# A change to a kernel

A Trainium2 kernel in Tile. Each change is traced through the code before it is run; then its result is given, and at the end why.

## The inputs

From the reference program:

~~~python
D_MODEL = 1024
BATCH = 1
SEQ = 256
DEPTH = 1
CHUNK = 64
EXPAND = 2
E_A = EXPAND * D_MODEL // 2
E_B = EXPAND * D_MODEL // 2
A_GROUPS = 8
A_BLOCK = 128
B_GROUPS = 8
CONV_WIDTH = 31
PLE_DIM = 256
NORM_EPS = 1e-6
LN_EPS = 1e-5
N_IN = 3 * E_A + 3 * E_B + 2 * D_MODEL
SPLIT_IDX = [E_A, 2 * E_A, 3 * E_A, 3 * E_A + E_B, 3 * E_A + 2 * E_B,
             3 * E_A + 3 * E_B, 3 * E_A + 3 * E_B + D_MODEL]
HEAD_DIM = 64
N_HEADS_A = 8
N_HEADS_B = 8
D_A = N_HEADS_A * HEAD_DIM
D_B = N_HEADS_B * HEAD_DIM
N_IDX_HEADS = 8
IDX_DIM = 64
D_RNN = 512
N_RNN_BLOCKS = 8
RNN_BLOCK = D_RNN // N_RNN_BLOCKS
CONV_WIDTH_2 = 4
LRU_C = 8.0
D_FF = 4 * D_MODEL
MOBA_BLOCK = 256
MOBA_TOPK = 3
DSA_MAX_TOPK = 256
Q_BLOCK = 128
N_BUCKETS = 32
MAX_DISTANCE = 128
N_BRANCHES = 3
N_ATTN_HEADS = N_HEADS_A + N_HEADS_B
EPS = 1e-6
NEG = -1e30
D_IN = sum(IN_SPLITS)
IN_OFFSETS = tuple(int(o) for o in np.cumsum(IN_SPLITS)[:-1])
_drawn_inputs = setup_inputs
def setup_inputs(seed=0):
    out = dict(first_inputs(seed))
    for name, value in second_inputs(seed + 1).items():
        if name != "x":
            out[name + "_2"] = value
    return out
def setup_inputs(seed=0):
    import zlib
    import numpy as np
    out = dict(_drawn_inputs(seed))
    spreads = {}
    factors = {'b_in': 3.315,
     'a_ln_g': 3.936,
     'a_ln_b': 6.404,
     'b_conv_b': 4.24,
     'b_gn_g': 3.392,
     'b_gn_b': 6.577,
     'ple_norm_g': 9.977,
     'b_r_2': 8.0,
     'b_i_2': 7.289,
     'a_bs': 2.895}
    for name, (base, spread) in spreads.items():
        noise = np.random.default_rng([zlib.crc32(name.encode()), seed]).standard_normal(out[name].shape)
        drawn = base * np.exp(spread * noise) if base else spread * noise
        out[name] = __import__('jax').numpy.asarray(drawn.astype(out[name].dtype))
    for name, factor in factors.items():
        out[name] = (out[name] * factor).astype(out[name].dtype)
    return out
~~~

## The kernel

This version passes the check below. Parts that the changes do not touch are left out, as marked.

~~~python
import math
from collections import deque
import numpy as np
import concourse.bass as bass
import concourse.tile as tile
from concourse import mybir
from concourse.masks import make_identity
from concourse._compat import with_exitstack
F32 = mybir.dt.float32
F32R = mybir.dt.float32r
AF = mybir.ActivationFunctionType
ALU = mybir.AluOpType
# ... lines 13 to 16 left out
S = 256
D = 1024
NEG = -1e30
GONE = -3e38
TAPS = 31
SCALAR_TAPS = 24
NF = 383
VEC = {}
_n = 0
for _name, _c in (
    ("norm_g", 8), ("lam", 4), ("b_in", 64), ("conv_w", TAPS * 8), ("conv_b", 8), ("gn_g", 8), ("gn_b", 8),
    ("ple_g", 8), ("final_g", 8), ("mix_g", 8), ("conv_w2", 16), ("conv_b2", 4), ("b_r", 4), ("b_i", 4),
    ("mlp_g", 8),
):
    VEC[_name] = _n
    _n += _c
NVEC = _n
NVEC0 = VEC["b_in"]
LOADS, SPLITS = 4, 4
AHEAD = 0.8
SLACK = 1.0
FIRST = 1.0
WARM = 9
HEAD = 'x0 x1 w0 x2 x3 s0 w1 x4 x5 x6 x7 w2 s1 w3'.split()
SPLIT2 = (0,)
LEAD = 2
FULL = ()
class Landed:
    def __init__(self):
        self.writes, self.reads, self.tags, self.before = {}, {}, {}, {}
    @staticmethod
    def span(ap):
        dims = [tuple(d) for d in ap.ap]
        lo = ap.offset % dims[0][0] if dims[0][0] > 0 else ap.offset
# ... lines 51 to 57 stand in the diff
        name = ap.tensor.name
        t = self.latest(self.reads.get(name, ()), *self.span(ap), unit)
        old = self.before.get(name)
        if old:
            t = max([t] + [self.latest(log.get(old, ()), 0, 1 << 30, unit) for log in (self.writes, self.reads)])
        return t
    def put(self, ap, t, unit):
        lo, hi = self.span(ap)
        w = self.writes.setdefault(ap.tensor.name, [])
        w[:] = [e for e in w if not (lo <= e[0] and e[1] <= hi)] + [(lo, hi, t, unit)]
    def read(self, ap, t, unit):
        lo, hi = self.span(ap)
        r = self.reads.setdefault(ap.tensor.name, [])
        r[:] = [e for e in r if not (lo <= e[0] and e[1] <= hi and e[3] is unit)] + [(lo, hi, t, unit)]
    def pool(self, pool, bufs):
        def tile(shape, dtype, tag, name, **k):
            t = pool.tile(shape, dtype, tag=tag, name=name, **k)
            old = self.tags.setdefault((id(pool), tag), [])
            n = k.get("bufs", bufs)
            if len(old) >= n:
                self.before[t.tensor.name] = old[-n]
            old.append(t.tensor.name)
# ... lines 80 to 87 stand in the diff
            aps = [v for v in (*a, *k.values()) if isinstance(v, bass.AP)]
            outs = [k["out"] if "out" in k else a[0]] + [v for n, v in k.items() if n == "accum_out"]
            begin = max([self.now] + [self.landed.at(v, self) for v in aps] + [self.landed.idle(o, self) for o in outs])
            self.now = begin + self.price(name, a, k, outs[0], aps)
            for v in aps:
                self.landed.read(v, self.now + 0.15, self)
            for o in outs:
                self.landed.put(o, self.now + self.lag, self)
            return op(*a, **k)
        return call
def _size(ap):
    n = 1
    for _, c in list(ap.ap)[1:]:
        n *= c
    return n
def _in_psum(ap):
    return ap.space == PSUM
def price_pe(name, a, k, out, aps):
    n = _size(out)
    if name == "transpose":
        return 0.107
    if a[2].dtype == F32R:
        return n / 2400 + 0.002
    return 4 * max(n, 128) / 2400
def price_dve(name, a, k, out, aps):
    n = max(_size(v) for v in aps)
    if name == "reciprocal":
        return 0.07 + n / 120
    if name in ("tensor_scalar", "tensor_copy"):
        two = not any(_in_psum(v) for v in aps)
        return 0.067 + n / (1920 if two else 960) + 0.06 * any(isinstance(v, bass.AP) for v in a[2:4])
# ... lines 119 to 129 left out
            t += 1.3
        return t
def price_pool(name, a, k, out, aps):
    if name == "memset":
        return 0.05 + _size(out) / 1150
    return 1.05 if name == "dma_start" else 0.3 + _size(out) * 0.165
def price_dma(name, a, k, out, aps):
    return 0.05 + _size(out) * 512 / 360e3
class Group:
    def __init__(self, w, nh, x, evac, cols=512, tok=False, pre=None, full=False):
        self.w, self.nh, self.x, self.evac = w, nh, x, evac
        self.cols, self.tok, self.pre, self.full = cols, tok, pre, full
        self.nk = 1024 // cols
class Chain:
    def __init__(self, rank, steps, after, ready):
        self.rank, self.steps, self.after, self.ready = rank, deque(steps), list(after), ready
        self.first = True
@with_exitstack
def tile_kernel(ctx, tc, xT, pT, vec, rows, ws, relx, onehot, wri, w_in, w_pa, w_pb, w_out,
                w_gate, w_ple, w_in2, w_kw, w_pa2, w_pb2, w_pc2, w_o, w_up, w_down, out):
    nc = tc.nc
    ctx.enter_context(tc.manual_schedule())
    cst = ctx.enter_context(tc.tile_pool(name="cst", bufs=1))
    raws = ctx.enter_context(tc.tile_pool(name="raws", bufs=4))
    wsp = ctx.enter_context(tc.tile_pool(name="wsp", bufs=5))
    act = ctx.enter_context(tc.tile_pool(name="act", bufs=23))
    tmp = ctx.enter_context(tc.tile_pool(name="tmp", bufs=4))
    psa = ctx.enter_context(tc.tile_pool(name="psa", bufs=4, space=PSUM))
    psx = ctx.enter_context(tc.tile_pool(name="psx", bufs=4, space=PSUM))
    scr = ctx.enter_context(tc.tile_pool(name="scr", bufs=1, space=DRAM))
    landed = Landed()
# ... lines 161 to 170 stand in the diff
    def side(steps, after=(), rank=SIDE, ready=0.0):
        c = Chain(rank, [(*s, {})[:3] for s in steps], after, ready)
        k = len(chains)
        while k and chains[k - 1].rank > rank:
            k -= 1
        chains.insert(k, c)
        return c
    def start_of(c):
        unit, _, slots = c.steps[0]
        for d in c.after:
            if d.steps:
                return None
            c.ready = max(c.ready, d.ready + (FIRST if unit is PE and c.first else 0.0))
        if any(free[k] < n for k, n in slots.items() if n > 0):
            return None
        return max(c.ready, unit.now)
    def poll(till=0.0):
        now = max(PE.now, till)
        k = 0
        while k < len(chains):
            c = chains[k]
            unit, fn, slots = c.steps[0]
            t = start_of(c)
            if t is not None and (t <= now if unit is PE else c.ready <= max(now, unit.now) and unit.now <= now + AHEAD):
                for s, n in slots.items():
                    free[s] -= max(n, 0)
                fn()
                for s, n in slots.items():
                    free[s] -= min(n, 0)
                c.steps.popleft()
                c.first = False
                c.ready = unit.now + unit.lag
                if c.steps and c.steps[0][0] is PE:
# ... lines 204 to 217 left out
    def finish(wanted):
        wanted = [c for c in wanted if c.steps]
        till = 0.0
        while wanted:
# ... lines 222 to 225 left out
            if wanted:
                times = [t for t in map(start_of, chains) if t is not None]
                assert times, "side work is stuck"
                till = max(PE.now, till + 0.05, min(times))
    class Operand:
        def __init__(self, name, n=2):
            self.H, self.L = ([h4(f"{name}{p}{j}", F32R) for j in range(n)] for p in "HL")
            self.made = {}
# ... lines 234 to 240 left out
        def split(self, c, n, src):
            return [(A, lambda: copy(self.high(c, n), src)), (V, lambda: sub_low(self.low(c, n), src, self.high(c, n)))]
        def split_scaled(self, c, src, g):
# ... lines 244 to 246 left out
            return [(A, lambda: copy(self.high(c), src, g)), (V, low)]
# ... lines 248 to 253 left out
    def h4(name, dt=F32):
        return act([P, 4, S], dt, tag="h4", name=name)
    def two(name, dt=F32):
        return [h4(f"{name}{j}", dt) for j in range(2)]
    def t2(name, tag="t2", bufs=3):
        return tmp([P, 512], F32, tag=tag, name=name, bufs=bufs)
    def t1(name):
        return tmp([P, S], F32, tag="t1", name=name, bufs=1)
# ... lines 262 to 264 left out
        return tmp([P, n], F32, tag=f"s{n}", name=name, bufs=6)
    def aux(name):
        return psx([P, 512], F32, tag="aux", name=name)
    def flat(t, i):
        return t[:, 2 * i:2 * i + 2].rearrange("p a b -> p (a b)")
    def copy(o, i, scale=1.0):
        A.activation(o, i, AF.Copy, scale=scale)
# ... lines 272 to 275 left out
    def add(o, a, b):
        V.tensor_tensor(o, a, b, ALU.add)
    def rsqrt_cols(o, ps, n, scale, eps):
        V.tensor_scalar(o, ps, scale, eps, op0=ALU.mult, op1=ALU.add)
# ... lines 280 to 283 left out
    def token_squares(src, sums, b, name, after, keep=None, ready=0.0):
        for m in range(2):
# ... lines 286 to 290 left out
            def square(m=m, st=st):
                if keep is not None:
                    copy(keep[m][:, b * 512:(b + 1) * 512], st["p"])
                A.activation(t2("tsq"), st["p"], AF.Square, accum_out=sums[:, m, b:b + 1])
# ... lines 295 to 297 left out
    E = {}
    raw, wh, wl, made, halves = {}, {}, {}, {}, []
    def load(i, parts=1):
        if i < len(halves):
# ... lines 302 to 304 left out
            for k in range(parts):
                SYNC.dma_start(raw[i][:, k * n:(k + 1) * n], g.w[hb, :, k * n:(k + 1) * n])
    def split(i, parts=1):
        if i < len(halves) and not halves[i][0].full:
# ... lines 309 to 313 left out
            for k in range(parts):
                a, h, lo = (t[:, k * n:(k + 1) * n] for t in (r, wh[i], wl[i]))
                made[i].append(side([(A, lambda h=h, a=a: copy(h, a)), (V, lambda lo=lo, a=a, h=h: sub_low(lo, a, h))],
                                    rank=SPLIT, ready=landed.at(a, A)))
# ... lines 318 to 328 left out
    def col(name, c):
        return vt[:, VEC[name] + c:VEC[name] + c + 1]
    rowt = {}
    def row(name, i, a=0, n=D):
        if name not in rowt:
            rowt[name] = h4(name).rearrange("p a b -> p (a b)")
        SYNC.dma_start(rowt[name][:, a:a + n],
# ... lines 336 to 343 left out
    def scaled(name, gain, c, op, after=(), rank=EVAC, ready=0.0):
        op.put(c, 1, side(op.split_scaled(c, chunk(c), gain(c)), after, rank, ready))
    def spread_rows(name, r, n, after, rank=SOON, keep=True):
        st = {}
# ... lines 348 to 350 left out
        def s3():
            E[name] = t2(name, "rows", 1)
            copy(E[name][:, :n * S], st["p"][:, :n * S])
        return side([(PE, s2, {"aux": 1})] + ([(A, s3, {"aux": -1})] if keep else []), after, rank)
    def normed(name, gain, rows, after, rank=SOON, lead=0, slots={}):
# ... lines 356 to 367 left out
    def head():
        xg = E["xg"] = Operand("xg")
        st = {"p": aux("x0")}
        for _ in range(WARM):
            PE.matmul(st["p"][:, P:S], ones, ones, start=True, stop=True)
        SYNC.dma_start(x[0][:, 0:2], xT[0][:, 0:2])
        SYNC.dma_start(vt[:, :NVEC0], vec[:, :NVEC0])
        load(0, 2)
        SYNC.dma_start(x[0][:, 2:4], xT[0][:, 2:4])
        load(1)
        SYNC.dma_start(x[1], xT[1])
# ... lines 379 to 381 left out
        SYNC.dma_start(vt[:, NVEC0:], vec[:, NVEC0:])
# ... lines 383 to 394 left out
        def square(m):
            A.activation(t2("tsq"), st[m], AF.Square, accum_out=cols[:, m:m + 1])
# ... lines 397 to 399 left out
        free["aux"] -= 1
        for item in HEAD:
            kind, k = item[0], int(item[1])
            if kind == "x":
                scaled("xg", lambda c: col("norm_g", c), k, xg, rank=SPLIT, ready=landed.at(chunk(k), A))
            elif kind == "w":
                split(k, 2 if k in SPLIT2 else 1)
            elif k == 0:
                s0 = side([(A, lambda: A.activation(sq, x[0], AF.Square)), (V, lambda: halve(512)),
                           (V, lambda: halve(256)), (PE, total)], (), SPLIT, landed.at(x[0], A))
                turns = [side([(PE, lambda m=m: turn(m), {"aux": 1})], (), SPLIT, landed.at(x[1], PE))
# ... lines 411 to 420 left out
        E["xn"] = normed("xn", lambda c: col("norm_g", c), lambda: E["R1"][:, :S], [R1], URGENT,
# ... lines 422 to 426 left out
    def evac_v(hf):
        def f(ps, m):
# ... lines 429 to 454 left out
            if hf == 1 and m == 1:
                E["ws"] = h4("wst").rearrange("p a (b c) -> p (a b) c", b=2)
                SYNC.dma_start(E["ws"], ws)
                G.memset(E["ws"][64:128, :, 0:64], 0.0)
                row("abs", 3)
            return ev
        return f
    XN = lambda: E["xn"]
    plan.append(Group(w_in[0], 4, lambda: E["xg"], evac_v(0), tok=True))
    cv = []
    gn_done = [None] * 4
    def evac_ab(j):
        def f(ps, i):
            if i == 0:
                if j == 0:
                    cv.extend(two("cv"))
                return None
            sg = t2("sg").rearrange("p (a b) -> p a b", a=2)
            h, c0 = hpad[j // 2], 2 * (j % 2)
            acc = cv[j // 2][:, c0:c0 + 2]
            def gate(e):
                A.activation(sg[:, e], ps[1][:, e * S:(e + 1) * S], AF.Sigmoid, bias=col("b_in", 16 + 2 * j + e))
            def enter(e):
                V.scalar_tensor_tensor(h[:, c0 + e, 30:286], ps[0][:, e * S:(e + 1) * S],
                                       col("b_in", 8 + 2 * j + e), sg[:, e], op0=ALU.add, op1=ALU.mult)
            def first_tap(e):
                c = 2 * j + e
                A.activation(acc[:, e], h[:, c0 + e, 0:S], AF.Identity, bias=col("conv_b", c),
                             scale=col("conv_w", c))
            def tap(e, k):
                V.scalar_tensor_tensor(acc[:, e], h[:, c0 + e, k:k + S], col("conv_w", 8 * k + 2 * j + e),
                                       acc[:, e], op0=ALU.mult, op1=ALU.add)
            ev = side([(A, lambda: gate(0)), (A, lambda: gate(1)), (V, lambda: enter(0)), (V, lambda: enter(1))],
                      (), EVAC, PE.now + PE.lag)
# ... lines 489 to 505 stand in the diff
        st = {}
        a = acc.rearrange("p a b -> p (a b)")
        def s1():
            st["p"] = aux(f"gn{j}")
# ... lines 510 to 516 stand in the diff
            st["s"] = aux(f"gs{j}")
            for i in range(4):
                PE.matmul(st["s"][:, i:i + 1], st["q"][:, i * P:(i + 1) * P], ones[:, 0:1], start=True, stop=True)
        def s4():
            st["r"] = small("gnr", 4)
            V.tensor_scalar(st["r"], st["s"][:, :4], 1.0 / P, 1e-5, op0=ALU.mult, op1=ALU.add)
        def s4b():
            G.tensor_tensor(st["r"], st["r"], negh, ALU.pow)
        def s6():
            st["b"] = aux(f"gb{j}")
            spread(st["b"], st["r"], 4)
        def s7():
            mul(a, a, st["b"])
        return [(PE, s1, {"aux": 1, "gn": 1}), (A, s2, {"aux": -1}), (PE, s3, {"aux": 1}), (V, s4, {"aux": -1}),
                (G, s4b), (PE, s6, {"aux": 1}), (V, s7, {"aux": -1, "gn": -1})]
    for j in range(4):
        plan.append(Group(w_in[2 + j], 4, XN, evac_ab(j)))
    plan.append(Group(w_in[1], 4, XN, evac_v(1), tok=True))
    def evac_act(key, func, bcol, then=None):
        def mk(j):
            def f(ps, i):
                if i == 0:
                    E[key, j] = h4(f"{key}{j}")
                def act_(e):
                    A.activation(E[key, j][:, 2 * i + e], ps[i][:, e * S:(e + 1) * S], func,
                                 bias=col("b_in", bcol + 4 * j + 2 * i + e))
                ev = side([(A, lambda: act_(0)), (A, lambda: act_(1))], (), EVAC, PE.now + PE.lag)
                if then:
                    then(2 * j + i, ev)
                return ev
            return f
        return mk
    def gated(q, ev):
        j, k = divmod(2 * q, 4)
        st = {}
        u, z = E["u", j][:, k:k + 2], E["za", j][:, k:k + 2]
        def s1():
            st["p"] = aux(f"mx{q}")
            for i in range(2):
                for m in range(2):
                    PE.matmul(st["p"][:, i * S + m * P:i * S + (m + 1) * P],
# ... lines 558 to 568 left out
    def branch_b(q, ev):
# ... lines 570 to 572 left out
        def silu(e):
            A.activation(h[:, k + e], h[:, k + e], AF.Silu, bias=col("gn_b", 2 * q + e), scale=col("gn_g", 2 * q + e))
        if q == 0:
            E["yb"] = Operand("yb")
        E["yb"].put(2 * q, 2, side([(A, lambda: silu(0)), (A, lambda: silu(1)),
                                    (V, lambda: mul(h2, h2, E["zb", j][:, k:k + 2]))] + E["yb"].split(2 * q, 2, h2),
                                   [ev, gn_done[q]]))
# ... lines 580 to 583 left out
    ):
        ev_ = evac_act(key, func, bcol, then)
        for j in range(2):
            plan.append(Group(w_in[first + j], 4, XN, ev_(j), full=first + j in FULL))
        first += 2
    def evac_pa(j):
        def f(ps, i):
            if i == 0:
                E["mg", j] = h4(f"mg{j}")
            return side([(V, lambda: mul(flat(E["mg", j], i), ps[i], flat(E["sga", j], i)))], (), EVAC,
                        PE.now + PE.lag)
        return f
    def pre_pa():
        t = h4("pt")
        SYNC.dma_start(t[:, :2], pT)
        E["p"] = Operand("p", 1)
        E["p"].put(0, 2, side(E["p"].split(0, 2, t[:, :2]), (), SOON, landed.at(t[:, :2], A)))
        prep_bias()
    for j in range(2):
        plan.append(Group(w_pa[j], 4, lambda: E["ya"], evac_pa(j), pre=None if j else pre_pa))
    def evac_ple(j):
        def f(ps, i):
            if i == 0:
                E["px", j] = h4(f"px{j}")
            return side([(A, lambda: copy(flat(E["px", j], i), ps[i]))], (), EVAC, PE.now + PE.lag)
        return f
    for j in range(2):
        plan.append(Group(w_ple[j], 1, lambda: E["p"], evac_ple(j)))
    def merge(op, ps, i, j, t, gate):
# ... lines 613 to 616 left out
        ch = side(steps, (), EVAC, PE.now + PE.lag)
# ... lines 618 to 620 left out
    def evac_pb(j):
        def f(ps, i):
            if i == 0 and j == 0:
                E["m"] = Operand("m")
            return merge(E["m"], ps, i, j, flat(E["mg", j], i), flat(E["sgb", j], i))
        return f
    for j in range(2):
        plan.append(Group(w_pb[j], 4, lambda: E["yb"], evac_pb(j)))
    def residual(key, gain, ps, j, i, steps, keep=None, then=None):
# ... lines 630 to 633 left out
        ev = side(steps + [(V, lambda: add(flat(x[j], i), ps[i], flat(x[j], i)))], (), EVAC, PE.now + PE.lag)
        E[key, "a"].append(ev)
# ... lines 636 to 647 left out
    def evac_out(j):
        def f(ps, i):
            ev = residual("x1", lambda c: col("ple_g", c), ps, j, i, [])
            if j == 1 and i == 1:
                c = side([(V, lambda: mean_squares("x1", r2c)), (G, root(r2c, 2))], E["x1", "c"], SOON)
                E["R2c"] = spread_rows("R2", r2c, 1, [c])
            return ev
        return f
    for j in range(2):
        plan.append(Group(w_out[j], 4, lambda: E["m"], evac_out(j)))
    fgm = cst.tile([P, 8], F32, name="fgm")
    rr = cst.tile([P, 4], F32, name="rr")
    r3 = cst.tile([P, 2], F32, name="r3")
    def evac_gate(j):
        def f(ps, i):
            c0 = 4 * j + 2 * i
            if c0 == 0:
                mul(fgm, vt[:, VEC["final_g"]:VEC["final_g"] + 8], vt[:, VEC["mix_g"]:VEC["mix_g"] + 8])
                E["x2"] = Operand("x2")
                E["sqb"] = h4("sqb")
                E["x2", "s"] = small("x2", 4).rearrange("p (a b) -> p a b", a=2)
                E["x2", "c"], E["x2", "a"], E["x2", "q"] = [], [], []
            t = t2("gt", "gt", 2)
            t3 = t.rearrange("p (a b) -> p a b", a=2)
            xx = flat(x[j], i)
            def norm():
                mul(t3, ps[i].rearrange("p (a b) -> p a b", a=2), E["R2"][:, None, :S].to_broadcast([P, 2, S]))
            ev = side([(V, norm), (A, lambda: A.activation(t, t, AF.Sigmoid)),
                       (V, lambda: mul(t, t, flat(E["px", j], i))), (V, lambda: add(xx, xx, t))],
                      [E["R2c"]], EVAC, PE.now + PE.lag)
            for e in range(2):
# ... lines 679 to 685 stand in the diff
            def total():
                if c0:
                    add(flat(E["sqb"], 0), flat(E["sqb"], 0), st["q"])
            E["x2", "q"].append(side([(A, square, {"pr": 1}), (V, total, {"pr": -1})], [ev] + E["x2", "q"], SOON))
            E["x2", "a"].append(ev)
            if i == 1:
                E["x2", "c"] += token_squares(x, E["x2", "s"], j, "x2", E["x2", "a"][-2:])
            if i == 1 and j == 1:
                norm_in2()
            return ev
        return f
    for j in range(2):
        plan.append(Group(w_gate[j], 4, lambda: E["x1"], evac_gate(j)))
    def norm_in2():
        st = {}
        sqb = E["sqb"]
        def s2():
            st["p"] = aux("ss3")
            for m in range(2):
                PE.matmul(st["p"][:, m:m + 1], sqb[:, 2, m * P:(m + 1) * P], ones[:, 0:1], start=True, stop=True)
        def s3():
            mul(r3, rr[:, 0:2], rr[:, 0:2])
            mul(r3, r3, st["p"][:, 0:2])
            V.tensor_scalar(r3, r3, 1.0 / D, 1e-6, op0=ALU.mult, op1=ALU.add)
        def keep(c):
            V.scalar_tensor_tensor(chunk(c), chunk(c), col("final_g", c), E["R3"][:, :S], op0=ALU.mult, op1=ALU.mult)
        a = side([(V, lambda: add(sqb[:, 2], sqb[:, 0], sqb[:, 1])), (PE, s2, {"aux": 1})], E["x2", "q"], SOON)
        b = side([(V, lambda: mean_squares("x2", rr[:, 0:2])), (G, root(rr[:, 0:2], 2))], E["x2", "c"], SOON)
        E["rho"] = side([(V, s3, {"aux": -1}), (G, root(r3, 2)), (V, lambda: mul(rr[:, 2:4], r3, rr[:, 0:2]))],
                        [a, b], SOON)
        R3 = spread_rows("R3", rr, 2, [E["rho"]])
        E["xn2"] = normed("xn2", lambda c: fgm[:, c:c + 1], lambda: E["R3"][:, S:], [R3])
        E["x3"] = side([(V, lambda c=c: keep(c)) for c in range(8)], list(E["xn2"].made.values()))
    def prep_bias():
        st = {}
# ... lines 721 to 727 left out
        def s2():
            fs = t2("fs")
            copy(fs[:16, :384], st["p"][:16, :384])
            E["bsc"] = scr.tile([16, P, NF], F32, name="bsc")
            nc.gpsimd.dma_start(E["bsc"], fs[:16, None, :NF].to_broadcast([16, P, NF]))
        E["fs"] = side([(PE, s1, {"aux": 1}), (A, s2, {"aux": -1})], ready=PE.now + 8)
    def load_bias():
        sc = E["bsc"]
        for b in range(4):
            E["bias", b] = h4(f"bias{b}")
            nc.gpsimd.dma_start(E["bias", b], bass.AP(tensor=sc.tensor, offset=sc.offset + 4 * b * P * NF + 127,
                                                      ap=[[NF - 1, P], [P * NF, 4], [1, S]]))
# ... lines 740 to 774 left out
    def evac_val(b):
        def f(ps, m):
# ... lines 777 to 783 left out
            return side([(A, lambda: copy(t[:, m * 512:(m + 1) * 512], ps[m], rr[:, 2 + m:3 + m]))], [E["rho"]], EVAC,
                        PE.now + PE.lag)
        return f
    for b in range(2):
        plan.append(Group(w_in2[b], 4, lambda: E["x2"], evac_val(b), tok=True))
    XN2 = lambda: E["xn2"]
    def evac_xc(ps, i):
# ... lines 791 to 795 left out
        t, acc = E["xcp"], E["xcv"]
        def begin(c):
            A.activation(acc[:, c], t[:, c, 0:S], AF.Identity, bias=col("conv_b2", c), scale=col("conv_w2", c))
        def tap(c, k):
            V.scalar_tensor_tensor(acc[:, c], t[:, c, k:k + S], col("conv_w2", 4 * k + c), acc[:, c],
                                   op0=ALU.mult, op1=ALU.add)
        ev = side([(A, lambda: copy(t[:, 2 * i:2 * i + 2, 3:259], ps[i].rearrange("p (a b) -> p a b", a=2)))], (),
                  EVAC, PE.now + PE.lag)
        for c in (2 * i, 2 * i + 1):
            E["xcc"].append(side([(A, lambda c=c: begin(c))] + [(V, lambda c=c, k=k: tap(c, k)) for k in range(1, 4)],
                                 [ev]))
        return ev
    def evac_yc(ps, i):
# ... lines 809 to 811 left out
        ev = side([(A, lambda: A.activation(flat(E["gy"], i), ps[i], AF.Gelu_apprx_tanh))], (), EVAC,
                  PE.now + PE.lag)
        if i == 1:
# ... lines 815 to 817 left out
            for c in range(4):
                st = {}
                def s1(c=c, st=st):
                    st["p"] = aux(f"lru{c}")
                    for t in range(2):
                        PE.matmul(st["p"][:, t * S:(t + 1) * S], wrd[:, t, c], E["xcv"][:, c], start=True, stop=True)
                def s2(c=c, st=st):
                    A.activation(E["gr"][:, c], st["p"][:, :S], AF.Sigmoid, bias=col("b_r", c))
                    A.activation(E["gi"][:, c], st["p"][:, S:], AF.Sigmoid, bias=col("b_i", c))
                gates.append(side([(PE, s1, {"aux": 1}), (A, s2, {"aux": -1})], [ev, E["xcc"][c]]))
# ... lines 828 to 830 left out
            def roots(i):
                A.activation(flat(E["sqt"], i), flat(E["ta"], i), AF.Sqrt)
# ... lines 833 to 837 left out
    def lru(c):
# ... lines 839 to 841 left out
        q, e = w[:, c, 0:S], E["xcv"][:, c]
# ... lines 843 to 852 left out
    plan.append(Group(w_in2[2], 4, XN2, evac_xc))
    plan.append(Group(w_in2[3], 4, XN2, evac_yc))
    def evac_keep(key, then=None):
        def f(ps, i):
# ... lines 857 to 860 left out
            ev = side([(A, lambda: copy(flat(t, i), ps[i]))], (), EVAC, PE.now + PE.lag)
            E[key, "c"].append(ev)
            if i == 1 and then:
                then()
            return ev
        return f
    wi = cst.tile([P, 2, 8], F32, name="wi")
    kk = cst.tile([P, S], F32, name="kk")
    sel = cst.tile([P, 384], F32, name="sel")
    sc = cst.tile([P, 384], F32, name="sc")
    spans = ((0, 0, P), (1, P, 384))
    def half(h):
        return slice(64 * (h % 2), 64 * (h % 2) + 64)
    def qk(ps, q, k, h):
        PE.matmul(ps[:, 0:P], q[half(h), h // 2, 0:P], k[:, 0:P], start=True, stop=True)
        PE.matmul(ps[:, P:384], q[half(h), h // 2, P:S], k, start=True, stop=True)
    def evac_kw(ps, i):
        p = ps[0]
        wt = t1("wiT")
        V.memset(sc, 0.0)
        st = {}
        def turn():
            st["p"] = aux("wi")
            for m in range(2):
                PE.transpose(st["p"][:, m * 8:(m + 1) * 8], wt[64:72, m * P:(m + 1) * P], ident[64:72, 64:72])
        ev = side([(A, lambda: copy(wt[64:72], p[64:72, :S])), (A, lambda: copy(kk[0:64], p[0:64, :S])),
                   (A, lambda: copy(kk[64:128], p[0:64, :S]))], (), EVAC, PE.now + PE.lag)
        w = side([(PE, turn, {"aux": 1}),
                  (A, lambda: copy(wi.rearrange("p a b -> p (a b)"), st["p"][:, :16]), {"aux": -1})], [ev])
        heads = []
        for h in range(8):
            sh = {}
            def s1(h=h, sh=sh):
# ... lines 894 to 900 stand in the diff
                                       op0=ALU.mult, op1=ALU.add)
            heads.append(side([(PE, s1, {"aux": 1}), (A, s2, {"aux": -1, "ix": 1}),
                               (V, lambda h=h, sh=sh: s3(h, sh, *spans[0])),
                               (V, lambda h=h, sh=sh: s3(h, sh, *spans[1]), {"ix": -1})], [w] + E["qi", "c"]))
        def causal():
            V.scalar_tensor_tensor(sc, sc, 8.0 ** -0.5 * 64.0 ** -0.5, cneg, op0=ALU.mult, op1=ALU.add)
        def best(a, b):
            m8 = small("m8", 8)
            V.max(m8, sc[:, a:b])
            V.match_replace(sc[:, a:b], m8, sc[:, a:b], GONE)
        def mask():
            V.tensor_scalar(sel, sc, -2e38, NEG, op0=ALU.is_gt, op1=ALU.mult)
        E["sel"] = side([(V, causal)] + [(V, lambda a=a, b=b: best(a, b)) for _ in range(8) for _, a, b in spans]
                        + [(V, mask)], heads)
        return ev
    plan.append(Group(w_in2[4], 4, XN2, evac_keep("qi")))
    plan.append(Group(w_kw, 1, XN2, evac_kw, cols=128))
    def attend(br, hb):
        st = {}
        q, k, v = E[f"q{br}"], E[f"k{br}"], va[br]
        y = E["y", br]
        def s1():
            st["p"] = []
            for i in range(2):
                h = 2 * hb + i
                ps = aux(f"s{br}{hb}{i}")
                qk(ps, q, k[half(h), h // 2], h)
                st["p"].append(ps)
            st["s"] = tmp([P, 2, 384], F32, tag="sm", name="sm", bufs=2)
        def s2(i):
            h = 8 * br + 2 * hb + i
            b = E["bias", h // 4][:, h % 4]
            V.scalar_tensor_tensor(st["s"][:, i, 0:P], st["p"][i][:, 0:P], 0.125, b[:, P:S], op0=ALU.mult,
                                   op1=ALU.add)
            V.scalar_tensor_tensor(st["s"][:, i, P:384], st["p"][i][:, P:384], 0.125, b, op0=ALU.mult,
                                   op1=ALU.add)
        def s2b():
            add(st["s"], st["s"], sel[:, None, :].to_broadcast([P, 2, 384]))
        def s3():
            mx = small("mx", 6)
            V.tensor_reduce(mx, st["s"].rearrange("p a (b c) -> p (a b) c", b=3), AXX, ALU.max)
            m3 = mx.rearrange("p (a b) -> p a b", a=2)
            V.tensor_tensor(m3[:, :, 1], m3[:, :, 1], m3[:, :, 2], ALU.max)
            st["m"] = small("nm", 4)
            V.tensor_scalar(st["m"].rearrange("p (a b) -> p a b", a=2), m3[:, :, 0:2], -1.0, None, op0=ALU.mult)
        def s4(i):
            if i == 0:
                st["l"] = small("l", 4)
            for m, a, b in spans:
                c = slice(2 * i + m, 2 * i + m + 1)
                A.activation(st["s"][:, i, a:b], st["s"][:, i, a:b], AF.Exp, bias=st["m"][:, c],
                             accum_out=st["l"][:, c])
        def s5():
            V.reciprocal(st["l"], st["l"])
            for i in range(2):
                for m, a, b in spans:
                    V.tensor_scalar(st["s"][:, i, a:b], st["s"][:, i, a:b], st["l"][:, 2 * i + m:2 * i + m + 1],
                                    None, op0=ALU.mult)
        def s6():
            st["q"] = []
            for i in range(2):
                ps = aux(f"pt{br}{hb}{i}")
                for b in range(3):
                    PE.transpose(ps[:, b * P:(b + 1) * P], st["s"][:, i, b * P:(b + 1) * P], ident)
# ... lines 965 to 971 stand in the diff
            st["y"] = aux(f"y{br}{hb}")
            for i in range(2):
                h = 2 * hb + i
                o = st["y"][64 * i:64 * i + 64]
                PE.matmul(o[:, 0:S], v[:, h * 64:(h + 1) * 64], st["t"][i][:, 0:S], start=True, stop=False,
                          skip_group_check=True)
                PE.matmul(o[:, P:S], v[:, 512 + h * 64:512 + (h + 1) * 64], st["t"][i][:, S:384], start=False,
                          stop=True, skip_group_check=True)
        return [(PE, s1, {"aux": 2, "sm": 1}), (V, lambda: s2(0), {"aux": -1}), (V, lambda: s2(1), {"aux": -1})] + (
            [(V, s2b)] if br else []) + [
            (V, s3), (A, lambda: s4(0)), (A, lambda: s4(1)), (V, s5), (PE, s6, {"aux": 2, "sm": -1}),
            (A, lambda: s7(0), {"aux": -1, "pt": 1}), (A, lambda: s7(1), {"aux": -1, "pt": 1}),
            (PE, s8, {"aux": 1, "pt": -2}), (A, lambda: copy(y.high(hb), st["y"][:, :S])),
            (V, lambda: sub_low(y.low(hb), st["y"][:, :S], y.high(hb)), {"aux": -1})]
    def attention(br):
        def f():
            E["y", br] = Operand(f"y{br}", 1)
            for hb in range(4):
                E["y", br].put(hb, 1, side(attend(br, hb), [E["lru"]] + E[f"q{br}", "c"] + E[f"k{br}", "c"]
                                           + ([E["sel"]] if br else [])))
        return f
    for br in range(2):
        plan.append(Group(w_in2[5 + 2 * br], 4, XN2, evac_keep(f"q{br}")))
        plan.append(Group(w_in2[6 + 2 * br], 4, XN2, evac_keep(f"k{br}", attention(br))))
    for i in range(6):
        plan.append(Group(w_in2[9 + i], 4, XN2, evac_keep(f"g{i}")))
    def pre_merge():
        prev = list(E["y", 0].made.values()) + list(E["y", 1].made.values())
        for i in (4, 5, 0, 1, 2, 3):
            t = E[f"g{i}"]
            prev = [side([(A, lambda t=t: A.activation(t, t, AF.Sigmoid))], prev + E[f"g{i}", "c"], SOON)]
            E[f"g{i}", "c"] = prev
    def evac_pc(j):
        def f(ps, i):
# ... lines 1006 to 1008 left out
            return side([(V, lambda: mul(flat(E["m2", j], i), ps[i], flat(g, i)))], E[f"g{4 + j}", "c"], EVAC,
                        PE.now + PE.lag)
        return f
    def evac_p2(br, j):
        def f(ps, i):
# ... lines 1014 to 1016 left out
            return merge(E["m2"] if br else None, ps, i, j, flat(E["m2", j], i), flat(E[f"g{2 * br + j}"], i))
        return f
    for j in range(2):
        plan.append(Group(w_pc2[j], 2, lambda: E["yc"], evac_pc(j), pre=pre_merge if j == 0 else None))
    for br, w in ((0, w_pa2), (1, w_pb2)):
        for j in range(2):
            plan.append(Group(w[j], 2, lambda br=br: E["y", br], evac_p2(br, j)))
    r4 = cst.tile([P, 2], F32, name="r4")
    def evac_o(j):
        def f(ps, i):
            if j == 0 and i == 0:
                finish([E["x3"]])
                E["xt"] = [h4(f"xt{m}").rearrange("p a b -> p (a b)") for m in range(2)]
                row("fin", 4)
            ev = residual("x4", lambda c: col("mlp_g", c), ps, j, i, [], E["xt"])
# ... lines 1032 to 1035 left out
    for j in range(2):
        plan.append(Group(w_o[j], 4, lambda: E["m2"], evac_o(j)))
    def evac_up(n):
        def f(ps, i):
            if n == 0 and i == 0:
                E["h"] = Operand("h", 8)
            op, c, t = E["h"], 4 * n + 2 * i, t2("rl", "gt", 2)
            t3 = t.rearrange("p (a b) -> p a b", a=2)
            ch = side([(A, lambda: A.activation(t, ps[i], AF.Relu)),
                       (A, lambda: A.activation(op.high(c, 2), t3, AF.Square)), (V, lambda: mul(t, t, t)),
                       (V, lambda: sub_low(op.low(c, 2), t3, op.high(c, 2)))], (), EVAC, PE.now + PE.lag)
            op.put(c, 2, ch)
            return ch
        return f
    for n in range(8):
        plan.append(Group(w_up[n], 4, lambda: E["x4"], evac_up(n)))
    ss = cst.tile([P, 2, 2], F32, name="ss")
    def evac_down(cg):
        def f(ps, m):
            finish([E["r4"]])
            sl = slice(cg * 512, (cg + 1) * 512)
            xt, xa = E["xt"][m][:, sl], E["xt"][m][:, 0:512]
            def close():
                add(r, ss[:, m, 0:1], ss[:, m, 1:2])
                V.tensor_scalar(r, r, 1.0 / D, 1e-6, op0=ALU.mult, op1=ALU.add)
            def early():
                copy(xa, xa, r)
                nc.scalar.dma_start(out[m * P:(m + 1) * P, 0:512], xa)
            def late():
                V.tensor_scalar(y, y, r, None, op0=ALU.mult)
                nc.sync.dma_start(out[m * P:(m + 1) * P, 512:1024], y)
# ... lines 1067 to 1073 stand in the diff
                c = side([(V, close), (G, root(r, 1))], [sq], SPLIT)
                side([(A, early)], [c], SPLIT)
                side([(V, late)], [c, gain], SPLIT)
            return ev
        return f
    for cg in range(2):
        plan.append(Group(w_down[cg], 16, lambda: E["h"], evac_down(cg), tok=True))
    halves += [(g, hb) for g in plan for hb in range(g.nh)]
    head()
    banks = X = None
    readers = [[], []]
    for i, (g, hb) in enumerate(halves):
        if hb == 0:
            if g.pre:
                g.pre()
            X = g.x()
            finish(readers.pop(0))
            readers.append([])
            banks = [psa([P, 512], F32, tag="acc", name=f"acc{i}_{b}") for b in range(2 if g.cols > P else 1)]
        if g.full:
            W = raw.pop(i).rearrange("p (k c) -> p k c", k=g.nk)
        else:
            H = wh.pop(i).rearrange("p (k c) -> p k c", k=g.nk)
            L = wl.pop(i).rearrange("p (k c) -> p k c", k=g.nk)
            parts = made.pop(i)
        last = hb == g.nh - 1
        for n in range(2 if g.tok else g.cols // P):
            o = banks[n] if g.tok else banks[n // 2][:, (n % 2) * S:(n % 2 + 1) * S]
            ns = slice(n * P, (n + 1) * P)
            opens = hb == 0 and (g.tok or n % 2 == 0)
            for k in range(g.nk):
# ... lines 1105 to 1114 left out
            if last and (g.tok or n % 2 == 1 or g.cols == P):
                ev = g.evac(banks, n if g.tok else n // 2)
                if ev:
                    readers[-1].append(ev)
# ... lines 1119 to 1124 left out
def _bucket(d):
    n = np.maximum(d, 0)
    nf = np.maximum(n, 1).astype(np.float32)
    large = 16 + (np.log(nf / np.float32(16)) / np.float32(math.log(8.0)) * np.float32(16)).astype(np.int32)
# ... lines 1129 to 1137 left out
def layout(a):
# ... lines 1139 to 1141 left out
    u, v, za, ab, ag, zb, ga, gb = (part(w, i) for i in range(8))
    abg = []
    for j in range(4):
        abg += [ab[:, j * 256:(j + 1) * 256], ag[:, j * 256:(j + 1) * 256]]
# ... lines 1146 to 1149 left out
    d["xT"] = np.ascontiguousarray(xx.T.reshape(2, 4, P, S).transpose(0, 2, 1, 3))
    pp = np.asarray(a["p"])[0, 0]
    d["pT"] = np.ascontiguousarray(pp.T.reshape(2, P, S).transpose(1, 0, 2))
    vecs = {
        "norm_g": a["norm_g"], "b_in": border, "conv_w": a["b_conv_w"], "conv_b": a["b_conv_b"],
# ... lines 1155 to 1177 left out
    w2 = np.asarray(a["w_in_2"])[0]
    o = np.cumsum([0, 512, 512, 512, 512, 512, 512, 512, 64, 8, 512, 512, 3072])
    qa, ka, va, qb, kb, vb, qi, ki, wi, xc, yc, gates = (w2[:, o[i]:o[i + 1]] for i in range(12))
# ... lines 1181 to 1191 left out
def kernel(**inputs):
# ... lines 1193 to 1198 left out
    for name in ORDER:
# ... lines 1200 to 1202 left out
        args.append(t.ap())
    out = nc.dram_tensor("out_0_dram", (S, D), F32, kind="ExternalOutput").ap()
# ... lines 1205 to 1207 left out
    return np.asarray(r.results[0]["out_0_dram"]).reshape(1, S, D)
~~~

## The check

Each version is built for the chip and then run in the instruction-level simulator with its race detector on. The run must end, and the outputs must be finite and agree with the reference within bounds. A version can fail by a data race, a semaphore race, a deadlock, NaN or inf, wrong values, a read of memory that it has not written, or a refusal by the build. The simulator fills memory that was never written with NaN and refuses most reads of bytes that still belong to an earlier tile. Tile gives a tile its slot at its first write; tiles of one tag take their slots in the order in which the code first writes them, while other ready work may be reordered; a deadlock over slots is found when the kernel is built.

## Change 1, to the kernel above

~~~diff
--- before.py
+++ after.py
@@ -51,7 +51,7 @@
         return lo, lo + sum(s * (c - 1) for s, c in dims[1:]) + 1
     @staticmethod
     def latest(log, lo, hi, unit):
-        return max((unit.now if u is unit else t for a, b, t, u in log if a < hi and lo < b), default=0.0)
+        return max((t - unit.back if u is unit else t for a, b, t, u in log if a < hi and lo < b), default=0.0)
     def at(self, ap, unit):
         return self.latest(self.writes.get(ap.tensor.name, ()), *self.span(ap), unit)
     def idle(self, ap, unit):
@@ -80,8 +80,8 @@
             return t
         return tile
 class Unit:
-    def __init__(self, eng, price, landed, lag=0.25):
-        self.eng, self.price, self.landed, self.lag, self.now = eng, price, landed, lag, 0.0
+    def __init__(self, eng, price, landed, lag=0.25, back=0.25):
+        self.eng, self.price, self.landed, self.lag, self.back, self.now = eng, price, landed, lag, back, 0.0
     def __getattr__(self, name):
         op = getattr(self.eng, name)
         def call(*a, **k):
@@ -161,10 +161,10 @@
     act, tmp, raws, wsp, psa, psx = (landed.pool(p, n) for p, n in
                                      ((act, 23), (tmp, 4), (raws, 4), (wsp, 5), (psa, 4), (psx, 4)))
     A = Unit(nc.scalar, ScalarPrice(), landed)
-    V = Unit(nc.vector, price_dve, landed)
+    V = Unit(nc.vector, price_dve, landed, back=0.12)
     PE = Unit(nc.tensor, price_pe, landed)
     G = Unit(nc.gpsimd, price_pool, landed)
-    SYNC = Unit(nc.sync, price_dma, landed, lag=2.0)
+    SYNC = Unit(nc.sync, price_dma, landed, lag=2.0, back=2.0)
     chains = []
     free = {"aux": 4, "sm": 2, "pt": 4, "ix": 3, "pr": 3, "gn": 2}
     URGENT, SPLIT, EVAC, SOON, SIDE = range(5)
@@ -489,17 +489,25 @@
             begun = side([(A, lambda: first_tap(0)), (A, lambda: first_tap(1))], [ev])
             taps = [side([(V, lambda e=e, k=k: tap(e, k)) for k in range(1, TAPS - SCALAR_TAPS)
                           for e in range(2)], [begun])]
-            for k in range(TAPS - SCALAR_TAPS, TAPS):
+            both = {"a": acc.rearrange("p a b -> p (a b)")}
+            def weigh(t, k):
+                for e in range(2):
+                    copy(t[:, e * S:(e + 1) * S], h[:, c0 + e, k:k + S], col("conv_w", 8 * k + 2 * j + e))
+            def begin2():
+                both["b"] = t2("cva", "cva", 2)
+                weigh(both["b"], TAPS - SCALAR_TAPS)
+            begun2 = side([(A, begin2)], [begun])
+            for k in range(TAPS - SCALAR_TAPS + 1, TAPS):
                 st = {}
-                def weigh(k=k, st=st):
-                    st["t"] = t2("pr", "w2", 7)
-                    for e in range(2):
-                        copy(st["t"][:, e * S:(e + 1) * S], h[:, c0 + e, k:k + S], col("conv_w", 8 * k + 2 * j + e))
-                def gather(st=st):
-                    a = acc.rearrange("p a b -> p (a b)")
-                    add(a, a, st["t"])
-                taps.append(side([(A, weigh, {"pr": 1}), (V, gather, {"pr": -1})], [begun]))
-            gn_done[j] = side(group_norm(j, acc), taps + [g for g in gn_done[:j]])
+                which = "ab"[k % 2]
+                def product(k=k, st=st):
+                    st["t"] = t2("pr", "w2", 5)
+                    weigh(st["t"], k)
+                def gather(st=st, which=which):
+                    add(both[which], both[which], st["t"])
+                taps.append(side([(A, product, {"pr": 1}), (V, gather, {"pr": -1})], [begun2]))
+            joined = side([(V, lambda: add(both["a"], both["a"], both["b"]))], taps)
+            gn_done[j] = side(group_norm(j, acc), [joined] + gn_done[:j])
             return ev
         return f
     def group_norm(j, acc):
@@ -510,7 +518,7 @@
             for i in range(2):
                 PE.matmul(st["p"][:, i * S:(i + 1) * S], cen, acc[:, i], start=True, stop=True)
         def s2():
-            st["q"] = t2("gnq", "w2", 7)
+            st["q"] = t2("gnq", "w2", 5)
             A.activation(st["q"], st["p"], AF.Square)
             copy(a, st["p"])
         def s3():
@@ -679,7 +687,7 @@
                 scaled("x2", lambda c: fgm[:, c:c + 1], c0 + e, E["x2"], [ev])
             st = {}
             def square():
-                st["q"] = t2("sqb", "w2", 7) if c0 else flat(E["sqb"], 0)
+                st["q"] = t2("sqb", "w2", 5) if c0 else flat(E["sqb"], 0)
                 for e in range(2):
                     A.activation(st["q"][:, e * S:(e + 1) * S], chunk(c0 + e), AF.Square,
                                  scale=col("final_g", c0 + e))
@@ -894,7 +902,7 @@
                 sh["p"] = aux(f"ix{h}")
                 qk(sh["p"], E["qi"], kk[half(h)], h)
             def s2(sh=sh):
-                sh["t"] = t2("ix", "w2", 7)
+                sh["t"] = t2("ix", "w2", 5)
                 A.activation(sh["t"][:, :384], sh["p"][:, :384], AF.Relu)
             def s3(h, sh, m, a, b):
                 V.scalar_tensor_tensor(sc[:, a:b], sh["t"][:, a:b], wi[:, m, h:h + 1], sc[:, a:b],
@@ -965,7 +973,7 @@
                 st["q"].append(ps)
             st["t"] = []
         def s7(i):
-            t = t2("pt", "w2", 7)
+            t = t2("pt", "w2", 5)
             copy(t[:, :384], st["q"][i][:, :384])
             st["t"].append(t)
         def s8():
@@ -1067,7 +1075,7 @@
             ev = side([(V, lambda: V.scalar_tensor_tensor(xt, ps[m], r4[:, m:m + 1], xt, op0=ALU.mult, op1=ALU.add))],
                       (), EVAC, PE.now + PE.lag)
             sq = side([(A, lambda: A.activation(t2("sqd"), xt, AF.Square, accum_out=ss[:, m, cg:cg + 1]))], [ev], EVAC)
-            y = t2("y", "w2", 7) if cg else xt
+            y = t2("y", "w2", 5) if cg else xt
             gain = side([(V, lambda: mul(y, xt, rowt["fin"][:, sl]))], [ev] if cg else [sq], EVAC)
             if cg:
                 r = small("rf", 1)
~~~

### Trace

1. The hunks, in order.
   - `Landed.latest`: a unit's own entries now count as `t - unit.back` instead of `unit.now`. Host-side times only.
   - `Unit.__init__`: new `back=0.25`. V is built with 0.12, SYNC with 2.0.
   - `evac_ab`: the 24 Scalar-engine taps are split over two accumulators, `acc` and a new tile of tag `"cva"`, bufs 2, [P,512] F32. New chains are `begun2` and `joined`.
   - Tag `"w2"` goes from 7 to 5 buffers in `gnq`, `sqb`, `ix`, `pt`, `y` and the conv products.

2. Times. `latest` feeds `begin`, `at` and `idle`, so it decides when `poll` emits a step, not which data a step depends on. `back` is stored in `__init__` before any use, so `__getattr__` does not forward it to the engine. An entry written by a unit holds `now + lag`, and a read holds `now + 0.15`. Subtracting `back` brings either near the unit's own time. Tile still draws every wait from the accesses, so this moves emission order only.

3. Space. Per partition, "w2" was 7 × 2048 = 14336 bytes. Now "w2" is 5 × 2048 = 10240 and "cva" is 2 × 2048 = 4096, again 14336. No growth.

4. Arithmetic of the split. `TAPS - SCALAR_TAPS` = 7. The Vector taps run k = 1..6 into `acc`, and `first_tap` supplies k = 0. `begin2` writes the k = 7 product into both halves of `both["b"]`. The loop runs k = 8..30, 23 products: k = 8 gives `"ab"[0]` = "a", k = 9 "b", k = 30 "a". `joined` adds b into a. All 31 taps are counted once.

5. Names and closures. `product(k=k, st=st)` and `gather(st=st, which=which)` bind per trip. `both`, `h`, `c0` and `acc` belong to one call of `f`. Is `both["b"]` read before it exists? Each product chain has `[begun2]` in `after`, and `start_of` returns None while `d.steps` is non-empty, so `begin2` has been emitted. `joined` waits for all of `taps`, and `group_norm` waits for `[joined]`.

6. Operands. `weigh` is a Scalar-engine Copy with a per-partition scale, SBUF to SBUF, the same call form as the removed code. `add` has both inputs in SBUF at partition 0, so the Trainium skill's different-quadrant hazard for two-input Vector instructions does not arise. `acc` viewed as `p (a b)` is contiguous: `cv[...][:, c0:c0+2]` is two rows of S.

7. "w2" at 5 buffers. Conv products hold at most 3 ("pr") and `gnq` at most 2 ("gn"): 5. In attention "pt" allows 4 and "ix" 3, together 7, above 5. Can they meet? The `ix` heads are inserted before `attend` with the same rank, and `attend` also waits for `E["lru"]` and for the q and k groups, about 20 µs of PE later. The heads need about 5 µs of Vector work and are polled first, so a meeting looks unlikely, though no printed count forbids it. The `y` tiles are two. Left as a lesser risk.

8. "cva" at 2 buffers. Who bounds the number of live tiles? The dictionary reads `free = {"aux": 4, "sm": 2, "pt": 4, "ix": 3, "pr": 3, "gn": 2}`; it has no entry for "cva". `begun2 = side([(A, begin2)], [begun])` takes no slot and waits only for its own `begun`. Nothing ties `begin2` of j = 2 to `joined` of j = 0.
   - j = 0: first buffer, held until `joined(0)` on V.
   - j = 1: second buffer, held until `joined(1)`.
   - j = 2: needs the first buffer, hence `joined(0)`.
   - j = 3: needs the second, hence `joined(1)`.

9. What does `joined(0)` need? Every gather of j = 0, and each gather reads a product that A writes. If `begin2(2)` is emitted on A ahead of some `product(0)`, A stands at `begin2(2)` waiting for V, V waits for that product, and the product is behind `begin2(2)` on A. The kernel enters `tc.manual_schedule()`, which by its name keeps the code's order per engine; its body is not shown. ScalarE's queue is strict FIFO by the Trainium skill, so at run time nothing overtakes.

10. Can that order be emitted? A group of 4 halves costs 4 × 24 matmuls × 0.109 ≈ 10.5 µs on PE, so j = 2 becomes ready about 21 µs after j = 0, and j = 3 about 31 µs after.
    - V by then, at roughly n/960: eight weight-half subtractions of 1024 ≈ 9 µs, `enter` ≈ 1.3, 12 taps ≈ 4, leaving about 6.6 µs, or some 11 gathers of 0.6.
    - So about half of j = 0's 23 gathers remain when j = 2 is ready. The backlog grows: j = 1 has hardly begun its products when j = 3 is ready.

11. Does list order protect it? Chains of equal rank keep insertion order, so a `product(0)` is tried before `begun(2)`. But a product needs "pr", and `start_of` returns None when `free["pr"]` is 0; `poll` then passes on down the list. `begun(2)` and `begin2(2)` need no slot, so in any moment with three products outstanding A takes them. A may run 0.8 µs ahead of PE and a gather waits until A's time plus 0.25, while V also takes SPLIT-rank subtractions of over 1 µs first. Three outstanding is ordinary. For j = 3 the window is over 20 µs long.

12. Correction to step 11: A is itself heavily loaded (products of about 0.75 µs plus splits of about 1 µs), so exhaustion of "pr" is not continuous. The estimate uses a `ScalarPrice` whose lines are partly left out. The order is probable, not proved. Line 204 onward of `poll` is left out too.

13. Other places. `group_norm` chains wait for `[joined] + gn_done[:j]`, a list plus a list, and entries below j are set. The `sqb` and `y` lines alter only the count. No race follows, since Tile orders the accesses that the change adds.

14. Weighing. Arithmetic, operands, names and space close. The open item is the unbounded "cva" tag: the third tile's first write on A may precede products on which the first tile's release depends, and the same recurs for the fourth. The lesser one is "w2" at 5 against 4 + 3. Both would appear as a slot cycle at build. The forecast is a deadlock, with doubt left by the unseen prices and by any reordering the builder may do.

Verdict before the run: it deadlocks (chance of passing: 37 in 100).

### Result

The version deadlocked.

~~~text
DeadlockException: Deadlock detected!
Tile cva_1133 (needed by I-1134, InstActivation from kernel.py::96) is waiting for a slot of tag 'cva' (without tag= or offset=, a tile's tag is its name) of pool 'tmp' (bufs=2); all of that tag's slots are held by cva_501, cva_702.
Tile raw34_1301 (needed by I-1302, InstDMACopy from kernel.py::96) is waiting for a slot of tag 'raw' of pool 'raws' (bufs=4); all of that tag's slots are held by raw30_1136, raw31_1174, raw32_1212, raw33_1257.
If the tiles on a line above must be live at the same time, raise bufs= for their tag or give some of them another tag.
  line 1213, in kernel: with tile.TileContext(nc) as tc:
~~~

## Trying a fix

Steps 8 to 11 found it: cva_1133, written by I-1134, needs one of the two slots of cva_501 and cva_702 before their `joined` can run; raw34_1301 likely follows. `free` must count "cva". Step 7's mismatch, 4 + 3 against 5 "w2" buffers, is closed by ordering `attend` after the heads.

~~~diff
--- before.py
+++ after.py
@@ -167,5 +167,5 @@
     SYNC = Unit(nc.sync, price_dma, landed, lag=2.0, back=2.0)
     chains = []
-    free = {"aux": 4, "sm": 2, "pt": 4, "ix": 3, "pr": 3, "gn": 2}
+    free = {"aux": 4, "sm": 2, "pt": 4, "ix": 3, "pr": 3, "gn": 2, "cva": 2}
     URGENT, SPLIT, EVAC, SOON, SIDE = range(5)
     def side(steps, after=(), rank=SIDE, ready=0.0):
@@ -497,5 +497,5 @@
                 both["b"] = t2("cva", "cva", 2)
                 weigh(both["b"], TAPS - SCALAR_TAPS)
-            begun2 = side([(A, begin2)], [begun])
+            begun2 = side([(A, begin2, {"cva": 1})], [begun])
             for k in range(TAPS - SCALAR_TAPS + 1, TAPS):
                 st = {}
@@ -507,5 +507,5 @@
                     add(both[which], both[which], st["t"])
                 taps.append(side([(A, product, {"pr": 1}), (V, gather, {"pr": -1})], [begun2]))
-            joined = side([(V, lambda: add(both["a"], both["a"], both["b"]))], taps)
+            joined = side([(V, lambda: add(both["a"], both["a"], both["b"]), {"cva": -1})], taps)
             gn_done[j] = side(group_norm(j, acc), [joined] + gn_done[:j])
             return ev
@@ -911,4 +911,5 @@
                                (V, lambda h=h, sh=sh: s3(h, sh, *spans[0])),
                                (V, lambda h=h, sh=sh: s3(h, sh, *spans[1]), {"ix": -1})], [w] + E["qi", "c"]))
+        E["heads"] = heads
         def causal():
             V.scalar_tensor_tensor(sc, sc, 8.0 ** -0.5 * 64.0 ** -0.5, cneg, op0=ALU.mult, op1=ALU.add)
@@ -996,5 +997,5 @@
             E["y", br] = Operand(f"y{br}", 1)
             for hb in range(4):
-                E["y", br].put(hb, 1, side(attend(br, hb), [E["lru"]] + E[f"q{br}", "c"] + E[f"k{br}", "c"]
+                E["y", br].put(hb, 1, side(attend(br, hb), [E["lru"]] + E["heads"] + E[f"q{br}", "c"] + E[f"k{br}", "c"]
                                            + ([E["sel"]] if br else [])))
         return f
~~~

`begin2` of a third tile is now emitted only after a `joined`, whose products and gathers all stand earlier, so the "cva" cycle cannot form. The "ix" and "pt" tiles no longer meet, and no buffer is added. The risk is emission order: a later convolution may hold "h4" tiles longer, and the 23 "h4" buffers have no entry in `free`, so a deadlock hidden by the first could show. A pass is more likely than not. Chance of passing: 70 in 100.

The patched version passed the check.

The run confirms that the version builds and passes in the simulator; it was not run on a chip. The "cva" count cures the fault and keeps the split into two accumulators. It gives up no overlap that two buffers allow: a third `begin2` could not run beside two unjoined sums in either version. That every step passes through these counts also rests on the left-out lines 204 to 209 of `poll`, 210 to 217 of `hurry` and 222 to 225 of `finish`. Putting `E["heads"]` before `attend` was not tested alone; it is a precaution that may give up some overlap of the heads with the first attention. No printed count covers "h4".

## Why change 1 failed

The deciding rule is that a tile's first write waits for a free slot of its tag, so where all of that tag's slots are held and the engine's order is fixed, whatever the release of at least one of the holders needs from the engine of that write has to stand ahead of the write in that order, directly or through other engines. That the write waits for a slot while others hold them all comes from the deadlock message; the missing count comes from the code.

Before the change all products went into `acc`, and their short-lived "w2" tiles were counted by "pr". No second tile lived from `begin2` to `joined`.

On a chip. The build stops while the instructions are being ordered, so no program exists and nothing reaches a chip.

The trace in hindsight. Step 8 decided it: no entry for "cva" in `free`, and no tie from a later `begin2` to an earlier `joined`. Steps 9 and 11 supply the cycle through A's order.

The recounts hold: 14336 bytes before and after, 23 loop products, 12 Vector taps, 4 × 24 × 0.109 ≈ 10.5 µs.

Step 2 is too general where it says that subtracting `back` brings either entry near the unit's own time: a read by SYNC is entered at `now + 0.15` and comes out 1.85 µs before that time. This touches host-side times only.

Step 9 guessed at `manual_schedule` from its name. Steps 10 to 12 rest on left-out matmul and price lines and on left-out lines of `poll`. The result settles that a third tile was blocked; it does not confirm the microseconds.

Step 7's doubt, "w2" at 5 against 4 + 3, never showed in a run. In the patched version `attend` is emitted only after the heads, so the "ix" and "pt" counts are no longer taken together.

To carry over. When a change to a hand-ordered emitter adds a tile tag whose release needs later work on the same engine, check that something keeps the number of tiles whose release is not yet emitted within `bufs`: a slot count taken at the first write and returned at the last read, or an order between the chains.
